# A change to a kernel

A Trainium2 kernel in raw Bass. Each change is traced through the code before it is run; then its result is given, and at the end why.

## The inputs

From the reference program:

~~~python
D_MODEL = 1024
BATCH = 1
SEQ = 512
DEPTH = 2
N_A_LAYERS = DEPTH // 2
N_B_LAYERS = DEPTH - N_A_LAYERS
HEAD_DIM = 64
RWKV_HEADS = D_MODEL // HEAD_DIM
D_DECAY_LORA = max(32, int(round(1.8 * D_MODEL ** 0.5 / 32)) * 32)
D_AAA_LORA = max(32, int(round(1.8 * D_MODEL ** 0.5 / 32)) * 32)
D_MV_LORA = max(32, int(round(1.3 * D_MODEL ** 0.5 / 32)) * 32)
D_GATE_LORA = max(32, int(round(0.6 * D_MODEL ** 0.8 / 32)) * 32)
GN_EPS = 64e-5
N_Q_HEADS = D_MODEL // HEAD_DIM
N_KV_HEADS = 2
GROUP = N_Q_HEADS // N_KV_HEADS
WINDOW = 128
BLOCK = WINDOW
FFN_DIM = 4 * D_MODEL
RMS_EPS = 1e-6
DEPTH_2 = 1
CTX_LEN = 256
GRID_W = 64
RET_W = D_MODEL // 2
RET_HEADS = 4
RET_HEAD_DIM = RET_W // RET_HEADS
FOURIER_W = D_MODEL - RET_W
FOURIER_GROUPS = 4
FOURIER_GROUP_DIM = FOURIER_W // FOURIER_GROUPS
MIX_W = RET_W + FOURIER_W
IN_W = 4 * RET_W + FOURIER_W
D_FF = ((8 * D_MODEL // 3 + 127) // 128) * 128
CONV_WIDTH = 3
CHUNK = 128
ROPE_BASE = 10000.0
NORM_EPS = 1e-6
def setup_inputs(seed=0):
    out = dict(first_inputs(seed))
    for name, value in second_inputs(seed + 1).items():
        if name != "x":
            out[name + "_2"] = value
    return out
def setup_inputs(seed=0):
    import zlib
    import numpy as np
    out = dict(_drawn_inputs(seed))
    spreads = {}
    factors = {'a_w1': 8.0,
     'a_w2': 8.0,
     'a_gn_g': 5.183,
     'a_gn_b': 4.317,
     'kv_norm': 8.0,
     'k_gain': 8.0,
     'b_q_gain': 8.0,
     'b_sinks': 96.64,
     'b_ada_2': 2.683,
     'g_mix_pre_2': 2.745,
     'g_mix_post_2': 17.422,
     'g_ffn_pre_2': 3.058,
     'g_ffn_post_2': 17.031,
     'conv_b_2': 25.625}
    for name, (base, spread) in spreads.items():
        noise = np.random.default_rng([zlib.crc32(name.encode()), seed]).standard_normal(out[name].shape)
        drawn = base * np.exp(spread * noise) if base else spread * noise
        out[name] = __import__('jax').numpy.asarray(drawn.astype(out[name].dtype))
    for name, factor in factors.items():
        out[name] = (out[name] * factor).astype(out[name].dtype)
    return out
~~~

## The kernel

This version passes the check below. Parts that the changes do not touch are left out, as marked.

~~~python
import math
from contextlib import ExitStack, contextmanager
import numpy as np
import concourse.bass as bass
from concourse import mybir
F32 = mybir.dt.float32
F32R = mybir.dt.float32r
ALU = mybir.AluOpType
ACT = mybir.ActivationFunctionType
AX = mybir.AxisListType
P = 128
C = 1024
CB = C // P
T = 512
# ... lines 15 to 20 left out
CTX = 256
RH = 4
LORA_W, LORA_A, LORA_G = 64, 64, 160
# ... lines 24 to 32 left out
    at = 0
# ... lines 34 to 53 left out
def constants():
# ... lines 55 to 81 left out
    after = np.maximum(e, 0).astype(np.float32)
    before = np.maximum(-e, 0).astype(np.float32)
# ... lines 84 to 95 left out
    dl = np.stack([np.stack([np.cos(a), -np.sin(a)]) for a in kl]) / math.sqrt(T)
    dft_l = dl.reshape(2, 2, 2, P, T // 2).transpose(3, 0, 1, 2, 4)
    f = lambda a: np.ascontiguousarray(a, np.float32)
    return {
        "k_sq": f(squares), "k_heads": f(heads), "k_tri": f(tri), "k_band": f(band),
        "k_after": f(after), "k_before": f(before), "k_cos": f(cos), "k_sin": f(sin), "k_ramp": f(ramp),
        "k_cpos": f(cpos.reshape(P, 4)), "k_dftc": f(dft_c), "k_dftl": f(dft_l),
# ... lines 103 to 105 left out
        self.sem, self.name, self.book, self.n = sem, name, book, 0
        self.first, self.marks = 0, None
    def step(self, *marks):
        self.n += 1
        for m in marks:
            self.book[self.name, m] = self.n
            if self.marks is not None:
                self.marks.append(m)
        return 1
    def at(self, what, loop=None, ago=0):
        v = what if isinstance(what, int) else self.book[self.name, what] if "built" in self.book else self.book.get((self.name, what), 1)
        if loop is None:
            return v
        per = self.book.get((self.name, "per turn", loop.name), 1)
        return loop.i * per + (v - ago * per if (self.name, what) in self.book or isinstance(what, int) else 1)
# ... lines 121 to 135 left out
def program(nc, t, out, book):
    ctx = ExitStack()
    with ctx:
        KB = 1024
        base = 16640
        def at(name, kb, shape, dt=F32):
            return nc.alloc_sbuf_tensor_at(name, [P] + list(shape), dt, offset=base + int(kb * KB))
# ... lines 143 to 151 left out
        SLOTS = 4
        raw = [at(f"raw{s}", 16 + 4 * s, [1024]) for s in range(SLOTS)]
        whi = [at(f"whi{s}", 32 + 4 * s, [1024], F32R) for s in range(SLOTS)]
# ... lines 155 to 160 left out
        PB = [ctx.enter_context(nc.psum_tensor(f"bank{i}", [P, 512], F32)) for i in range(8)]
        def sem(name):
            return ctx.enter_context(nc.semaphore(name))
        STEP = {}
        for owner, names in (
# ... lines 166 to 172 stand in the diff
                s.owner = owner
                STEP[n] = s
        @contextmanager
        def turns(eng, owner, name, n, units):
            mine = [s for s in STEP.values() if s.owner == owner]
# ... lines 178 to 186 left out
        in_c, in_k, in_v, in_tri = sem("in_c"), sem("in_k"), sem("in_v"), sem("in_tri")
        in_ctx, rc_out, rc_in = sem("in_ctx"), sem("rc_out"), sem("rc_in")
# ... lines 189 to 224 left out
        XT, SIGT = lambda8("XT", 64), at("SIGT", 64, [TB, C])
# ... lines 226 to 235 left out
        xmh = [at(f"xmh{i}", 192 + 2 * i, [T], F32R) for i in range(NR)]
        xml = [at(f"xml{i}", 192 + 6 + 2 * i, [T], F32R) for i in range(NR)]
        SQT = [at(f"sqt{i}", 192 + 2 * i, [T]) for i in range(2)]
        RS = at("RS", 204, [T])
# ... lines 240 to 252 stand in the diff
        KNF, RK = at("KNF", 204, [T]), at("RK", 204, [T])
        CXF, CSQ = at("CXF", 176, [CB, CTX]), [at(f"CSQ{i}", 184 + i, [CTX]) for i in range(CB)]
        CPT, RCF = at("CPT", 205, [CTX]), at("RCF", 204, [CTX])
        KNI, RKS = at("KNI", 204, [T]), at("RKS", 7.5, [T])
# ... lines 257 to 285 left out
        AC = 6 * C // 4
        ADW = [at(f"ADW{i}", 144 + 6 * i, [AC]) for i in range(4)]
        AX_ = 2 * C // 4
        ADS = [at("ADS0", 168, [AC]), at("ADS1", 196, [AX_])]
# ... lines 290 to 400 left out
        def chunk(c):
            return slice(c * P, (c + 1) * P)
# ... lines 403 to 408 left out
        def _(sp):
# ... lines 410 to 434 left out
            rows = lambda w, k, n0=0: w[k * P:(k + 1) * P, n0:n0 + 1024]
            for u in range(4):
                load_rkv(u)
            sp.wait_ge(STEP["act_lora"].sem, STEP["act_lora"].at(("out", CB - 1)))
            sp.dma_start(gsp.rearrange("p (a b) -> p a b", a=CB), G[:]).then_inc(spill, 16)
            sp.wait_ge(STEP["dve_prep"].sem, STEP["dve_prep"].at("rc"))
# ... lines 441 to 460 left out
            def load_turn(layer, u0, tag, n, lp):
# ... lines 462 to 465 left out
                for j in range(8):
# ... lines 467 to 469 left out
                    if layer == 1 and tag == "c" and j == 2:
# ... lines 471 to 473 left out
                        sp.dma_start(CX[:], t["ctx"]).then_inc(in_ctx, 16)
# ... lines 475 to 485 left out
            sp.dma_start(BAND[:], t["k_band"]).then_inc(in_c, 16)
# ... lines 487 to 492 left out
            for j in range(8):
                load(UCTX + j, rows(t["w_in_2"], j, 512))
            for j in range(6):
                load(UIN + j, rows(t["w_in_2"], j))
# ... lines 497 to 500 left out
            for j in range(6, 16):
                load(UIN + j, rows(t["w_in_2"], j % 8, 1024 * (j // 8)))
# ... lines 503 to 505 left out
            for j in range(8):
                load(UOUT + j, rows(t["w_out_2"], (j + 4) % 8))
# ... lines 508 to 514 left out
            for j in range(NFB):
                load(UF + 44 + j, rows(t["w_down_2"], j))
            for n in ADDED:
                m, owner = DOWN[n], STEP["pool_ret" if n < BY_POOL else "dve_ffn"]
# ... lines 519 to 522 left out
        def _(act):
            an, am, al = STEP["act_norm"], STEP["act_mix"], STEP["act_lora"]
            pn, pl = STEP["pe_norm"], STEP["pe_lora"]
            def split_hi(u, loop=None):
# ... lines 527 to 529 left out
                if gain_of(u) is None or loop is not None:
                    act.activation(whi[u % SLOTS][:, :], raw[u % SLOTS][:, :], ACT.Copy).then_inc(w_hi, 1)
                else:
                    name, kb, n = gain_of(u)
                    act.activation(whi[u % SLOTS][:, 0:n], raw[u % SLOTS][:, 0:n], ACT.Copy, scale=col(name, kb))
                    act.activation(whi[u % SLOTS][:, n:2 * n], raw[u % SLOTS][:, n:2 * n], ACT.Copy, scale=col(name, kb + 1)).then_inc(w_hi, 1)
            def norm_stats(name, xb, n=T, ready=None):
                for kb in range(CB):
# ... lines 538 to 541 left out
                    act.activation(SQT[kb % 2][:, :n], xb(kb), ACT.Square).then_inc(an.sem, an.step(("sq", name, kb)))
                act.wait_ge(pn.sem, pn.at(("sum", name, CB - 1)))
                act.activation(RS[:, :n], PB[0][:, :n], ACT.Sqrt, scale=1.0 / C, bias=small[:, 0:1]).then_inc(an.sem, an.step(("root", name)))
            act.wait_ge(STEP["dve_norm"].sem, STEP["dve_norm"].at("eps"))
# ... lines 546 to 548 left out
            dp, dm = STEP["dve_prep"], STEP["dve_mix"]
            def plain_part(n):
                mu, kb = lora_mix(n)
                if n < CB:
                    act.wait_ge(STEP["dve_norm"].sem, STEP["dve_norm"].at(("h", kb)))
# ... lines 554 to 566 stand in the diff
                    act.wait_ge(dm.sem, dm.at(("lo", v - NR)))
                act.activation(XM[v % NR][:], now(kb), ACT.Copy, scale=OMU[:, 8 * mu + kb:8 * mu + kb + 1]).then_inc(am.sem, am.step(("t", v)))
            def mix_hi(v):
                act.wait_ge(dm.sem, dm.at(("mix", v)))
# ... lines 571 to 583 stand in the diff
                mix_plain(v)
            for u in range(3):
                split_hi(u)
            for v in range(2):
                mix_hi(v)
            for q in range(3 * CB):
                m, b = q % CB, PB[4 + q % 4]
                act.wait_ge(pl.sem, pl.at(("out", q)))
                if q < CB:
                    act.activation(G[:, m, :], b[:], ACT.Copy).then_inc(al.sem, al.step(("out", q)))
                elif q < 2 * CB:
                    act.activation(SIGT[:, m // 2, m % 2 * 512:m % 2 * 512 + 512], b[:], ACT.Sigmoid).then_inc(al.sem, al.step(("out", q)))
                else:
                    act.wait_ge(al.sem, al.at(("csq", CB - 1)))
                    act.activation(AA[:, m, :], b[:], ACT.Sigmoid, bias=col("a0", m)).then_inc(al.sem, al.step(("out", q)))
            act.wait_ge(pl.sem, pl.at("ctotal"))
            act.activation(RCF[:], PB[3][:, CTX:2 * CTX], ACT.Sqrt, scale=1.0 / (32 * C), bias=small[:, 0:1]).then_inc(al.sem, al.step("croot"))
            def take(v):
# ... lines 602 to 604 left out
                for m in range(4):
                    act.wait_ge(lin.sem, lin.at(("bank", v // 8, m)))
                    act.activation((K_, R, V)[p][:, 4 * half + m, :], PB[m][:], ACT.Copy).then_inc(aprep.sem, aprep.step(("taken", v // 8, m)))
            def squares(cb):
# ... lines 609 to 611 left out
                act.activation(KSQ[cb % 4][:], K_[:, cb, :], ACT.Square, scale=col("k_k", cb)).then_inc(aprep.sem, aprep.step(("ksq", cb)))
            def exps(cb):
                p = cb % 2
                if cb >= 2:
                    act.wait_ge(dp.sem, dp.at(("done", cb - 2)))
                else:
                    act.wait_ge(dp.sem, dp.at(("km", CB - 1)))
# ... lines 619 to 644 left out
            def score_copies(j):
                for job, dst in ((2, LL[j % 4][:]), (5, VT[j % 4][:]), (6, KT[:, :, tok(j)]), (7, BT[:, :, tok(j)])):
                    act.wait_ge(STEP["pe_score"].sem, STEP["pe_score"].at((j, job)))
                    act.activation(dst, pairs(PB[job][:]), ACT.Copy).then_inc(at_.sem, at_.step((j, job)))
            def inverse_copies(g):
                for lv in range(LEVELS):
                    for x in range(2):
                        act.wait_ge(STEP["pe_inv"].sem, STEP["pe_inv"].at(("q", g, lv, x)))
                        act.activation(QS[x][:], pairs(PB[x][:]), ACT.Copy).then_inc(ai.sem, ai.step(("q", g, lv, x)))
            def recurrence_copies(g):
                for i in range(2 * CB + 2):
                    if i < 2 * CB:
# ... lines 657 to 659 left out
                        act.activation(WB[i % 2][:], PB[i % 2][:, 0:HD], ACT.Copy).then_inc(ar.sem, ar.step(("w", g, i)))
                    if i >= 2:
                        n, cb = divmod(i - 2, CB)
                        act.wait_ge(pr.sem, pr.at(("y", g, i - 2)))
                        act.activation(RT[:, cb, tok(2 * g + n)], PB[6 + i % 2][:, 0:HD], ACT.Copy).then_inc(ar.sem, ar.step())
                        act.activation(KT[:, cb, tok(2 * g + n)], PB[6 + i % 2][:, 0:HD], ACT.Square).then_inc(ar.sem, ar.step(("y", g, i - 2)))
# ... lines 666 to 683 left out
                act.activation(inh[:, cb, :], RT[:, cb, :], ACT.Copy).then_inc(ag.sem, ag.step(("hi", cb)))
# ... lines 685 to 691 left out
            pad, prt, pf = (STEP["pe_" + n] for n in ("ada", "ret", "four"))
# ... lines 693 to 696 left out
                act.activation(dst[:, kb, :], X[:, kb, :], ACT.Copy, scale=1.0 if gain is None else col(gain, kb)).then_inc(an.sem, an.step(("hi", name, kb)))
# ... lines 698 to 703 left out
                act.activation(PART[name][:], bank[:], ACT.Copy).then_inc(an.sem, an.step(("part", name)))
# ... lines 705 to 737 left out
                            act.wait_ge(pad.sem, pad.at(("rows", tag), lp))
                            act.activation(ROWS[:], PB[0][:], ACT.Copy).then_inc(aad.sem, aad.step(("rows", tag)))
# ... lines 740 to 804 left out
                        act.wait_ge(da.sem, da.at(("to", p - 2)))
# ... lines 806 to 824 left out
                    act.activation(dst[:, kb, :n], tmp[kb % 2][:, :n], ACT.Identity, bias=shift(kb)).then_inc(aad.sem, aad.step(("hi", name, kb)))
# ... lines 826 to 889 left out
            def ret_hi(h):
                act.wait_ge(drt.sem, drt.at(("n", h)))
                act.activation(inh[:, h, :], RET[h % 2][:], ACT.Copy).then_inc(art.sem, art.step(("hi", h)))
            for g in range(RH):
                if g >= 1:
                    ret_square(g - 1)
                for j in range(2):
                    act.wait_ge(pf.sem, pf.at(("ab", g, j)))
                    act.activation(FAB[:, 2 * j:2 * j + 2, :].rearrange("p a b -> p (a b)"), PB[j][:], ACT.Copy).then_inc(af.sem, af.step(("ab", g, j)))
# ... lines 899 to 906 left out
                act.activation(inh[:, 4 + g, :].rearrange("p (b a) -> p a b", a=2), PB[2][:].rearrange("p (a b) -> p a b", a=2), ACT.Copy).then_inc(af.sem, af.step(("hi", g)))
# ... lines 908 to 913 left out
            def square_at(name, pos, block_):
# ... lines 915 to 917 left out
                act.activation(SQ4[pos % 4][:], block_, ACT.Square).then_inc(an.sem, an.step(("sq", name, kb)))
            def token_root(name, bank, columns):
                act.wait_ge(pn.sem, pn.at(("sum", name, STAT_ORDER[name][CB - 1])))
                act.activation(PARTS[:], bank[:], ACT.Copy).then_inc(an.sem, an.step(("part", name)))
                act.wait_ge(pn.sem, pn.at(("total", name)))
                act.activation(RTOK[:, 0, :], columns[:, 0:TB], ACT.Sqrt, scale=1.0 / (32 * C), bias=small[:, 0:1]).then_inc(an.sem, an.step(("root", name)))
            prs = STEP["pool_ret"]
# ... lines 925 to 937 left out
            def gated(s):
# ... lines 939 to 950 left out
                for j in range(2):
                    act.wait_ge(dff.sem, dff.at(("h", name, q, j), loop))
                    act.activation(GH[:, s.at[j]], HT[j][:], ACT.Copy).then_inc(affn.sem, affn.step(("hh", name, q, j)))
# ... lines 954 to 963 left out
        def _(dve):
            dn, dm, dl = STEP["dve_norm"], STEP["dve_mix"], STEP["dve_lora"]
            an, dp = STEP["act_norm"], STEP["dve_prep"]
            def split_lo(u, loop=None):
                dve.wait_ge(w_hi, turn(u + 1, loop))
                r, h, lo = raw[u % SLOTS], whi[u % SLOTS], wlo[u % SLOTS]
                if gain_of(u) is None or loop is not None:
                    dve.tensor_tensor(lo[:, :], r[:, :], h[:, :].bitcast(F32), ALU.subtract).then_inc(w_lo, 1)
                else:
                    name, kb, n = gain_of(u)
                    dve.scalar_tensor_tensor(lo[:, 0:n], r[:, 0:n], col(name, kb), h[:, 0:n].bitcast(F32), ALU.mult, ALU.subtract)
                    dve.scalar_tensor_tensor(lo[:, n:2 * n], r[:, n:2 * n], col(name, kb + 1), h[:, n:2 * n].bitcast(F32), ALU.mult, ALU.subtract).then_inc(w_lo, 1)
# ... lines 976 to 978 left out
                return dn.n
            dve.memset(small[:, 0:1], RMS_EPS).then_inc(dn.sem, dn.step())
            dve.memset(small[:, 1:2], GN_EPS).then_inc(dn.sem, dn.step("eps"))
            dve.wait_ge(in_v, 16)
# ... lines 983 to 990 stand in the diff
            dve.memset(hidw[64:65, :], 1.0).then_inc(dp.sem, dp.step("pad rows"))
            r = rstd("n0")
            dve.wait_ge(dn.sem, r)
            def lora_part(n):
                mu, kb = lora_mix(n)
                dve.wait_ge(STEP["act_lora"].sem, STEP["act_lora"].at(("t", n)))
                dve.scalar_tensor_tensor(xl[n % CB][:], shifted(kb), col("mu", 8 * mu + kb), xl[n % CB][:], ALU.mult, ALU.add).then_inc(dl.sem, dl.step(("x", n)))
            for q in range(4):
                dve.wait_ge(in_x[q], 16)
            for kb in range(CB):
                dve.scalar_tensor_tensor(now(kb), XT[:, kb, :], col("ln_mix0", kb), RS[:, :], ALU.mult, ALU.mult).then_inc(dn.sem, dn.step(("h", kb)))
# ... lines 1002 to 1009 stand in the diff
                dve.scalar_tensor_tensor(XM[v % NR][:], shifted(kb), col("mu", 8 * mu + kb), XM[v % NR][:], ALU.mult, ALU.add).then_inc(dm.sem, dm.step(("mix", v)))
            def mix_lo(v):
                dve.wait_ge(STEP["act_mix"].sem, STEP["act_mix"].at(("hi", v)))
                dve.tensor_tensor(xml[v % NR][:], XM[v % NR][:], xmh[v % NR][:].bitcast(F32), ALU.subtract).then_inc(dm.sem, dm.step(("lo", v)))
# ... lines 1014 to 1021 left out
            def key_mod(cb):
                dve.wait_ge(aprep.sem, aprep.at(("taken", cb // 4, cb % 4)))
                dve.wait_ge(STEP["act_lora"].sem, STEP["act_lora"].at(("out", 2 * CB + cb)))
                if cb >= 1:
                    dve.wait_ge(dp.sem, dp.at(("km", cb - 1)))
                dve.tensor_scalar(T1[:], AA[:, cb, :], 1.0, col("k_a", cb), ALU.subtract, ALU.mult).then_inc(dp.sem, dp.step(("t1", cb)))
                dve.wait_ge(dp.sem, dp.at(("t1", cb)))
                dve.scalar_tensor_tensor(KM[:, cb, :], T1[:], 1.0, K_[:, cb, :], ALU.add, ALU.mult).then_inc(dp.sem, dp.step(("km", cb)))
            def key_norms():
                dve.wait_ge(aprep.sem, aprep.at("kroot"))
                dve.tensor_scalar(KNF[:], KNF[:], 1e-12, None, ALU.max).then_inc(dp.sem, dp.step("kmax"))
                dve.wait_ge(dp.sem, dp.at("kmax"))
                dve.reciprocal(KNF[:], KNF[:]).then_inc(dp.sem, dp.step("kni"))
            def key_unit(cb):
                dve.wait_ge(pp.sem, pp.at(("bc", cb // 4)))
                dve.wait_ge(dp.sem, dp.at(("km", cb)))
                dve.wait_ge(aprep.sem, aprep.at(("ksq", cb)))
                dve.scalar_tensor_tensor(K_[:, cb, :], K_[:, cb, :], col("k_k", cb), PB[4 + cb % 4][:], ALU.mult, ALU.mult).then_inc(dp.sem, dp.step(("kn", cb)))
            def key_gate(cb):
                dve.wait_ge(dp.sem, dp.at(("kn", cb)))
                dve.tensor_tensor(AA[:, cb, :], K_[:, cb, :], AA[:, cb, :], ALU.mult).then_inc(dp.sem, dp.step(("t2", cb)))
            def decayed_keys(cb):
# ... lines 1044 to 1047 left out
                dve.wait_ge(dp.sem, dp.at(("t2", cb)))
                dve.scalar_tensor_tensor(RK[:], R[:, cb, :], col("r_k", cb), KM[:, cb, :], ALU.mult, ALU.mult).then_inc(dp.sem, dp.step(("rk", cb)))
                dve.wait_ge(aprep.sem, aprep.at(("exp", 2 * cb + 1)))
                dve.wait_ge(dp.sem, dp.at(("rk", cb)))
                dve.tensor_tensor(pairs(KT[:, cb, :]), pairs(KT[:, cb, :]), E2[p][:, :, 1:HC + 1], ALU.mult).then_inc(dp.sem, dp.step())
                dve.scalar_tensor_tensor(pairs(AT[:, cb, :]), pairs(AT[:, cb, :]), -1.0, E[p][:, :, 0:HC], ALU.mult, ALU.mult).then_inc(dp.sem, dp.step())
            def decayed_rest(cb):
                p = cb % 2
                dve.tensor_tensor(pairs(RT[:, cb, :]), pairs(RT[:, cb, :]), E[p][:, :, 1:HC + 1], ALU.mult).then_inc(dp.sem, dp.step())
                dve.tensor_tensor(FS[:, cb, 0:NCH - 1].unsqueeze(2), E[p][:, 0:NCH - 1, HC:HC + 1], E2[p][:, 1:NCH, 0:1], ALU.mult).then_inc(dp.sem, dp.step())
                dve.tensor_tensor(pairs(BT[:, cb, :]), pairs(BT[:, cb, :]), E2[p][:, :, 1:HC + 1], ALU.mult).then_inc(dp.sem, dp.step(("done", cb)))
            dve.wait_ge(STEP["act_lora"].sem, STEP["act_lora"].at("croot"))
            dve.reciprocal(RCF[:], RCF[:]).then_inc(dp.sem, dp.step("rc"))
# ... lines 1061 to 1080 left out
            dve.tensor_copy(RKS[:], PB[4][:]).then_inc(dp.sem, dp.step())
# ... lines 1082 to 1084 left out
            for cb in range(CB):
                dve.wait_ge(pp.sem, pp.at(("bonus", cb)))
                dve.tensor_tensor(BO[:, cb, :], V[:, cb, :], PB[cb][:], ALU.mult).then_inc(dp.sem, dp.step(("bonus", cb)))
# ... lines 1088 to 1092 left out
            def inverse_sums(g):
                for x in range(2):
                    dve.wait_ge(STEP["pool_score"].sem, STEP["pool_score"].at(("z0", 2 * g + x)))
# ... lines 1096 to 1151 left out
                dve.wait_ge(ag.sem, ag.at(("hi", cb)))
                dve.tensor_tensor(inl[:, cb, :], RT[:, cb, :], inh[:, cb, :].bitcast(F32), ALU.subtract).then_inc(dg.sem, dg.step(("lo", cb)))
# ... lines 1154 to 1183 left out
                    dve.wait_ge(an.sem, an.at(("hi", name, kb)))
                    if gain is None:
                        dve.tensor_tensor(dst_l[:, kb, :], X[:, kb, :], dst_h[:, kb, :].bitcast(F32), ALU.subtract).then_inc(dn.sem, dn.step(("lo", name, kb)))
                    else:
                        dve.scalar_tensor_tensor(dst_l[:, kb, :], X[:, kb, :], col(gain, kb), dst_h[:, kb, :].bitcast(F32), ALU.mult, ALU.subtract).then_inc(dn.sem, dn.step(("lo", name, kb)))
            dad, drt, df, dff = (STEP["dve_" + n] for n in ("ada", "ret", "four", "ffn"))
            aad, art, af, affn = (STEP["act_" + n] for n in ("ada", "ret", "four", "ffn"))
            pad, prt, pf = (STEP["pe_" + n] for n in ("ada", "ret", "four"))
# ... lines 1192 to 1227 left out
            def mlp(layer, u0, name, at_end=None, follow=None):
# ... lines 1229 to 1232 left out
                def work(tag, u, lp):
                    nm = name + tag
                    def hidden_lo(m):
                        dve.wait_ge(amlp.sem, amlp.at(("hh", nm, m), lp))
                        dve.wait_ge(STEP["pool_mlp"].sem, STEP["pool_mlp"].at(("hs", nm, m), lp))
                        dve.tensor_tensor(hidl[:, m, :], HS[m % 4][:], hidh[:, m, :].bitcast(F32), ALU.subtract).then_inc(dmlp.sem, dmlp.step(("hl", nm, m)))
# ... lines 1239 to 1253 left out
                    for m in range(CB):
# ... lines 1255 to 1257 left out
                            dve.wait_ge(STEP["pool_mlp"].sem, STEP["pool_mlp"].at(("hs", nm, m - 4), lp))
                        dve.scalar_tensor_tensor(HR[m % 4][:], PB[m][:], 0.0, RS[:], ALU.max, ALU.mult).then_inc(dmlp.sem, dmlp.step(("r", nm, m)))
                        if layer == 1 and m == 7:
                            dve.wait_ge(pad.sem, pad.at(("columns", tag), lp))
                            cols = PB[0][:, 0:16].rearrange("p (a b) -> p a b", b=4)
                            to = lambda n, at0: slice(at0 + n * {"a": 0, "c": 3}[tag], at0 + n * {"a": 0, "c": 3}[tag] + n) if lp is None else bass.ds(lp.i * n + n + at0, n)
# ... lines 1264 to 1364 left out
                    dve.tensor_tensor(TO[p % 2][:], OR[p % 2][:], PB[7][:, 256:512], ALU.mult).then_inc(da.sem, da.step(("to", p)))
# ... lines 1366 to 1368 left out
                    dve.wait_ge(da.sem, da.at(("to", p)))
# ... lines 1370 to 1396 left out
            def modulated(name, src, gain, tmp, dst_h, dst_l, shift, n=T, scale=None, between=lambda kb: None):
                if scale is None:
                    dve.wait_ge(dn.sem, rstd(name, n))
                def lo(kb):
                    dve.wait_ge(aad.sem, aad.at(("hi", name, kb)))
                    dve.scalar_tensor_tensor(dst_l[:, kb, :n], tmp[kb % 2][:, :n], shift(kb), dst_h[:, kb, :n].bitcast(F32), ALU.add, ALU.subtract).then_inc(dad.sem, dad.step(("lo", name, kb)))
                for kb in range(CB):
                    if kb >= 2:
                        dve.wait_ge(dad.sem, dad.at(("lo", name, kb - 2)))
# ... lines 1406 to 1469 left out
                    dve.wait_ge(art.sem, art.at(("hi", h - 2)))
                    dve.wait_ge(drt.sem, drt.at(("lo", h - 2)))
# ... lines 1472 to 1482 left out
                dve.wait_ge(art.sem, art.at(("hi", h)))
                dve.tensor_tensor(inl[:, h, :], RET[h % 2][:], inh[:, h, :].bitcast(F32), ALU.subtract).then_inc(drt.sem, drt.step(("lo", h)))
            def fourier_lo(g):
                dve.wait_ge(af.sem, af.at(("hi", g)))
                pairs = lambda b: b[:, 4 + g, :].rearrange("p (b a) -> p a b", a=2)
                dve.tensor_tensor(pairs(inl), PB[2][:].rearrange("p (a b) -> p a b", a=2), pairs(inh).bitcast(F32), ALU.subtract).then_inc(df.sem, df.step(("lo", g)))
# ... lines 1489 to 1531 left out
            dve.wait_ge(STEP["pool_ret"].sem, STEP["pool_ret"].at(("x", BY_POOL - 1)))
            modulated("fp", X, GF, TQ, inh, inl, lambda kb: adac[:, 24 + kb, 0:1], scale=PB[5])
            dve.wait_ge(spill, 32)
            dve.wait_ge(dad.sem, dad.at(("lo", "fp", CB - 1)))
            taps = vec[:, COLS["conv_w"]:COLS["conv_w"] + 176].rearrange("p (a b c) -> p a b c", a=4, b=2)
            row = lambda ap: ap.rearrange("p (r w) -> p r w", w=GRID)
            def gated(s):
                q, name, loop = s.q, s.name, s.loop
                if s.before is not None:
                    dve.wait_ge(dff.sem, prior(dff, "lo", s.before, 1))
# ... lines 1542 to 1558 left out
                for j in range(2):
                    dve.wait_ge(affn.sem, affn.at(("hh", name, q, j), loop))
                    dve.tensor_tensor(GL[:, s.at[j]], HT[j][:], GH[:, s.at[j]].bitcast(F32), ALU.subtract).then_inc(dff.sem, dff.step(("lo", name, q, j)))
# ... lines 1562 to 1570 left out
        def _(pe):
            pn, pl = STEP["pe_norm"], STEP["pe_lora"]
# ... lines 1573 to 1577 left out
            def total(name, bank):
                pe.wait_ge(STEP["act_norm"].sem, STEP["act_norm"].at(("part", name)))
# ... lines 1580 to 1584 left out
            def product(o, u, wc, xh, xl_, start, stop):
                w, r = whi[u % SLOTS], wlo[u % SLOTS]
# ... lines 1587 to 1589 left out
            def token_product(o, u, wc, xh, xl_, start, stop):
                w, r = whi[u % SLOTS], wlo[u % SLOTS]
# ... lines 1592 to 1594 left out
            pe.wait_ge(in_k, 16)
            sums("n0")
            pe.wait_ge(in_c, 16 * 9)
            dl, al = STEP["dve_lora"], STEP["act_lora"]
            pe.wait_ge(STEP["act_norm"].sem, STEP["act_norm"].at(("root", "n0")))
# ... lines 1600 to 1606 stand in the diff
                g = kb % 4
                pe.matmul(PB[3][32 * g:32 * g + 32, 0:CTX], sq("ones")[:, 0:32], CSQ[kb][:], start=kb < 4, stop=kb >= 4).then_inc(pl.sem, pl.step(("csum", kb)))
            for kb in range(CB):
                n = CB + 2 * kb
                pe.wait_ge(dl.sem, dl.at(("x", n + 1)))
# ... lines 1612 to 1635 stand in the diff
            def key_sum(i):
                if i == 0:
                    pe.wait_ge(al.sem, al.at(("out", 3 * CB - 1)))
                for q in range(4):
                    pe.wait_ge(aprep.sem, aprep.at(("ksq", 4 * i + q)))
# ... lines 1641 to 1643 left out
            def key_scale(i):
                pe.wait_ge(dp.sem, dp.at("kni"))
                for q in range(4):
                    if i == 1:
                        pe.wait_ge(dp.sem, dp.at(("kn", q)))
# ... lines 1649 to 1651 left out
            def decay_sums(cb):
                for half in range(2):
                    x = 2 * cb + half
                    if x < 3:
                        pe.wait_ge(dp.sem, dp.at(("kn", CB - 1)))
                    else:
                        pe.wait_ge(aprep.sem, aprep.at(("exp", x - 3)))
                    for j in range(2):
                        mm = pe.matmul(PB[5 + x % 3][:, j * 2 * (HC + 1):(j + 1) * 2 * (HC + 1)], SIGT[:, 2 * half + j, chunk(cb)], TRI[:], start=True, stop=True)
                    mm.then_inc(pp.sem, pp.step(("csn", x)))
            def bonus_sum(cb):
                pe.wait_ge(dp.sem, dp.at(("rk", cb)))
                pe.matmul(PB[4][rows_of(cb), :], sums_of(cb), RK[:], start=cb < 4, stop=cb >= 4).then_inc(pp.sem, pp.step(("rks", cb)))
            pe.wait_ge(in_tri, 16)
            for v in range(49):
                u, k = v // 2, v % 8
                if v < 48:
                    pe.wait_ge(STEP["dve_mix"].sem, STEP["dve_mix"].at(("lo", v)))
                    pe.wait_ge(w_lo, u + 1)
                    for m in range(4):
                        if k == 0 and v > 0:
                            pe.wait_ge(aprep.sem, aprep.at(("taken", v // 8 - 1, m)))
                        elif k == 0 and m == 3:
                            pe.wait_ge(al.sem, al.at("croot"))
                        c0 = v % 2 * 512 + m * P
                        product(PB[m][:], u, slice(c0, c0 + P), xmh[v % NR][:], xml[v % NR][:], k == 0, k == 7).then_inc(
# ... lines 1678 to 1688 left out
            def score_freed(j, job):
                if j == 0:
                    pe.wait_ge(dp.sem, dp.at(("bonus", job)))
# ... lines 1692 to 1725 left out
            def inverse(g):
                for lv in range(LEVELS):
                    for x in range(2):
                        j = 2 * g + x
                        pe.wait_ge(STEP["pool_score"].sem, STEP["pool_score"].at(("lm", j, lv)))
# ... lines 1731 to 1854 left out
            pad, prt, pf = (STEP["pe_" + n] for n in ("ada", "ret", "four"))
# ... lines 1856 to 1858 left out
            def mlp(layer, u0, name, prev):
                def rooted():
                    pe.wait_ge(STEP["act_norm"].sem, STEP["act_norm"].at(("root", name)))
                def work(tag, u, lp):
# ... lines 1863 to 1870 left out
                    if layer == 1:
                        pe.wait_ge(dmlp.sem, dmlp.at(("r", nm, 0), lp))
                        pe.wait_ge(dmo.sem, dmo.at(("sum", tag, CB - 1), lp))
                        for g in range(4):
                            part = ADS[0][:, g * T:g * T + T] if g < 3 else ADS[1][:]
                            mm = pe.matmul(PB[0][32 * g:32 * g + 32, :], sq("ones")[:, 0:32], part, start=True, stop=True)
                        mm.then_inc(pad.sem, pad.step(("rows", tag)))
                        def columns():
                            pe.wait_ge(aad.sem, aad.at(("rows", tag), lp))
# ... lines 1880 to 1897 left out
                    pe.wait_ge(STEP["dve_norm"].sem, STEP["dve_norm"].at(("lo", "kv", kb)))
# ... lines 1899 to 1989 left out
                    pe.wait_ge(*((da.sem, da.at(("to", p - 1))) if p else (dk.sem, dk.at(("qn", 3)))))
# ... lines 1991 to 2015 left out
            pe.wait_ge(da.sem, da.at(("to", 15)))
# ... lines 2017 to 2022 left out
                pe.wait_ge(dad.sem, dad.at(("lo", "ctx", k)))
# ... lines 2024 to 2092 left out
                    pe.wait_ge(af.sem, af.at(("hi", g - 1)))
                    pe.wait_ge(df.sem, df.at(("lo", g - 1)))
# ... lines 2095 to 2100 left out
            def inside(h, sb):
# ... lines 2102 to 2104 left out
                pe.matmul(PB[6][:], VL[:, sb, chunk(h)], PSC[sb][:], start=sb == 0, stop=False).then_inc(prt.sem, prt.step(("i", h, sb)))
# ... lines 2106 to 2146 left out
            def token_scales(name, columns, bank, free):
                pe.wait_ge(free[0].sem, free[0].at(free[1]))
                pe.wait_ge(STEP["act_norm"].sem, STEP["act_norm"].at(("part", name)))
                for tb in range(TB):
                    mm = pe.matmul(columns[:, tb:tb + 1], PARTS[:, chunk(tb)], sq("ones")[:, 0:1], start=True, stop=True)
                mm.then_inc(pn.sem, pn.step(("total", name)))
                pe.wait_ge(STEP["dve_norm"].sem, STEP["dve_norm"].at(("rstd", name)))
                for tb in range(TB):
                    mm = pe.matmul(bank[:, chunk(tb)], RTOK[:, 1, tb:tb + 1].to_broadcast([P, P]), sq("ident"), start=True, stop=True)
                mm.then_inc(pn.sem, pn.step(("spread", name)))
            h = RH - 1
            taken = {0: (af, ("ab", h, 0)), 1: (af, ("ab", h, 1)), 2: (df, ("lo", h)), 6: (drt, ("gated", h)), 7: (drt, ("n", h))}
            taken.update({SCORE_BANK(h, sb): (drt, ("p", h, sb)) for sb in range(1, 4)})
            wide(UOUT, inh, inl, "mx", ready=[(df, ("lo",))] * 4 + [(drt, ("lo",))] * 4, free=taken, order=(4, 5, 6, 7, 0, 1, 2, 3),
# ... lines 2161 to 2166 left out
            def up_pass(s):
                for k2 in range(4):
                    pe.wait_ge(w_lo, turn(s.u0 + k2 + 1, s.loop))
                    for a in range(2):
                        for m in range(4):
                            kb, c = 2 * k2 + a, a * 512 + (m % 2) * 256 + (m // 2) * P
                            if m == 0 and s.freed is None:
                                pe.wait_ge(dad.sem, dad.at(("lo", "fp", kb)))
                            if kb == 0 and s.freed is not None:
                                pe.wait_ge(dff.sem, prior(dff, "cv", s.freed, m))
                            product(PB[4 * s.q + m][:], s.u0 + k2, slice(c, c + P), inh[:, kb, :], inl[:, kb, :], kb == 0, kb == 7).then_inc(
                                lin.sem, lin.step(("bank", s.name, s.q, m), ("used", s.u0 + k2)))
            up_passes(pe, "pe", lambda *a: None, up_pass)
            for k in range(NFB):
                if k == 0:
                    pe.wait_ge(dff.sem, dff.at(("last", ("lo", "up", 1, 1))))
                if k >= NFB - 2:
                    pe.wait_ge(dff.sem, dff.at(("lo", "up1", 0, k - NFB + 2)))
                pe.wait_ge(w_lo, UF + 44 + k + 1)
                for m in DOWN:
                    if k == 0:
                        pe.wait_ge(dff.sem, dff.at(("last", ("cv", "up", 1, m - 4)) if m >= 4 else ("cv", "up1", 0, m)))
                    product(PB[m][:], UF + 44 + k, chunk(m), GH[:, k * T:(k + 1) * T], GL[:, k * T:(k + 1) * T], k == 0, k == NFB - 1).then_inc(
                        lin.sem, lin.step(("bank", "down", m), ("used", UF + 44 + k)))
                    if k == NFB - 1 and m == 2:
                        sums_round("fo", PB[4], 0, (dff, ("fo", 4)))
            sums_round("fo", PB[4], 4)
# ... lines 2194 to 2200 stand in the diff
            def prepare(j):
                for job in (0, 1):
                    pool.wait_ge(STEP["dve_score"].sem, STEP["dve_score"].at((j, job)))
                z = GBZ[j % 4][:, :, HC:P]
                pool.tensor_tensor(z, z, every(half_of("lvl4id", 1)), ALU.add).then_inc(pc.sem, pc.step(("z0", j)))
# ... lines 2206 to 2222 left out
            def mlp(layer, name):
                def work(tag, lp):
                    nm = name + tag
                    for m in range(CB):
# ... lines 2227 to 2229 left out
                        pool.tensor_tensor(HS[m % 4][:], HR[m % 4][:], HR[m % 4][:], ALU.mult).then_inc(STEP["pool_mlp"].sem, STEP["pool_mlp"].step(("hs", nm, m)))
# ... lines 2231 to 2236 left out
            prs = STEP["pool_ret"]
# ... lines 2238 to 2243 left out
INPUTS = ["a_w_rkv", "a_wo", "mlp_w1", "mlp_w2", "w_kv", "b_wq", "b_wo", "a_w1", "a_w2", "a_a1", "a_a2", "a_g1", "a_g2",
          "w_ada_2", "w_in_2", "w_out_2", "w_up_2", "w_down_2", "ctx"]
def layout(x, a):
    f = lambda v: np.asarray(v)
    arr = {}
    blocks = lambda v: f(v).reshape(-1, P).T
    arr["x"] = np.ascontiguousarray(f(x)[0].T.reshape(CB, P, T).transpose(1, 0, 2))
    arr["ctx"] = np.ascontiguousarray(f(a["ctx_2"])[0].T.reshape(CB, P, CTX).transpose(1, 0, 2))
    twice = lambda v: np.tile(f(v).reshape(-1), 2)[:, None]
    down = lambda v: np.broadcast_to(f(v).reshape(1, -1), (P, f(v).size))
    parts = {
# ... lines 2255 to 2261 left out
        "decay": np.concatenate([down(a["ret_decay_fwd_2"][0]), down(a["ret_decay_bwd_2"][0])], 1),
# ... lines 2263 to 2265 left out
    arr["vec"] = np.ascontiguousarray(np.concatenate([f(parts[n]).astype(np.float32) for n in COLS], 1))
    assert arr["vec"].shape == (P, N_COLS)
    arr["gn_sel"] = spread(f(a["a_gn_g"][0]).reshape(CB, P))
    arr["a_w_rkv"] = f(a["a_w_rkv"])[0]
    for n in ("a_wo", "b_wq", "b_wo", "a_w1", "a_w2", "a_a1", "a_a2", "a_g1", "a_g2", "w_ada_2", "w_in_2", "w_out_2", "w_up_2", "w_down_2"):
        arr[n] = f(a[n])[0]
# ... lines 2272 to 2278 stand in the diff
    ada = arr["w_ada_2"]
    arr["w_ada_2"] = np.concatenate([ada[:, c0 + i * n:c0 + (i + 1) * n] for i in range(4) for c0, n in ((0, C // 2), (2 * C, C))], 1)
    for n in ("mlp_w1", "mlp_w2", "w_kv"):
        arr[n] = f(a[n])
    arr.update(constants())
    return {n: np.ascontiguousarray(v) for n, v in arr.items()}
def declare(nc, arr):
    t = {n: nc.dram_tensor(f"in_{n}", v.shape, mybir.dt.from_np(v.dtype), kind="ExternalInput").ap() for n, v in arr.items()}
    out = nc.dram_tensor("out_0", (P, CB, T), F32, kind="ExternalOutput").ap()
    return t, out
def kernel(x, **a):
    import concourse.bacc as bacc
    from concourse.bass_utils import run_bass_kernel_spmd
    arr = layout(x, a)
    book = {}
    for _ in range(2):
        nc = bacc.Bacc("TRN2", target_bir_lowering=False, num_devices=1)
        t, out = declare(nc, arr)
        program(nc, t, out, book)
        book["built"] = True
    r = run_bass_kernel_spmd(nc, [{f"in_{n}": v for n, v in arr.items()}], core_ids=[0])
    y = r.results[0]["out_0"]
    return np.ascontiguousarray(y.transpose(1, 0, 2).reshape(C, T).T)[None]
~~~

## The check

Each version is built for the chip and then run in the instruction-level simulator with its race detector on. The run must end, and the outputs must be finite and agree with the reference within bounds. A version can fail by a data race, a semaphore race, a deadlock, NaN or inf, wrong values, a read of memory that it has not written, or a refusal by the build. The simulator fills memory that was never written with NaN and refuses most reads of bytes that still belong to an earlier tile. The race detector takes semaphore waits and drains, with what follows from them, as order. Queue order serves between TensorE's matmuls and transposes, except in the row-tile case below; on another engine it does not order a compute instruction's write after an earlier compute instruction's read, whatever the distance. It also counts as data races, when nothing orders them, two engines on one PSUM bank and 32-partition quadrant, reads included; two matmuls from different row tiles of one tiling mode into one bank and quadrant; and two Pool instructions in which different Q7 cores both read or both write the same 16 partitions, the cores being counted from each operand's start partition. A wait on an engine's compute instruction covers its earlier compute instructions. Most reads of SBUF or PSUM bytes last written under another tensor's name are refused, padding included.

## Change 1, to the kernel above

~~~diff
--- before.py
+++ after.py
@@ -166,7 +166,7 @@
             ("pe", "pe_lin pe_norm pe_lora pe_prep pe_score pe_inv pe_tok pe_rec pe_gn pe_kv pe_att pe_ada pe_ret pe_four"),
             ("act", "act_norm act_mix act_lora act_prep act_inv act_tok act_rec act_gn act_mlp act_kv act_att act_ada act_ret act_four act_ffn"),
             ("dve", "dve_norm dve_mix dve_lora dve_prep dve_score dve_inv dve_rec dve_gn dve_mlp dve_kv dve_att dve_mod dve_ada dve_ret dve_four dve_ffn"),
-            ("pool", "pool_prep pool_score pool_mlp pool_gn pool_ret"),
+            ("pool", "pool_prep pool_lora pool_score pool_mlp pool_gn pool_ret"),
         ):
             for n in names.split():
                 s = Steps(sem(n), n, book)
@@ -240,13 +240,14 @@
         XM = [at(f"XM{i}", 96.25 + 2 * i, [T]) for i in range(NR)]
         lw1 = at("lw1", 112.25, [CB, LORA_W])
         la1 = at("la1", 114.25, [CB, LORA_A])
-        lg1 = at("lg1", 116.25, [CB, LORA_G])
-        lw2 = at("lw2", 121.25, [C])
-        la2 = at("la2", 125.25, [C])
-        lg2a = at("lg2a", 129.25, [C])
-        lg2b = at("lg2b", 133.25, [C])
+        lg1 = at("lg1", 116.25, [CB, 2 * P])
+        low2 = {n: (at(f"l{n}2" if n[0] != "g" else f"lg2{n[1]}", kb, [C]), at(f"l{n}_hi", hi, [C], F32R), at(f"l{n}_lo", kb, [C], F32R))
+                for n, kb, hi in (("w", 124.25, 44), ("a", 128.25, 60), ("ga", 132.25, 64), ("gb", 136.25, 68))}
+        lw2, la2, lg2a, lg2b = (low2[n][0] for n in ("w", "a", "ga", "gb"))
         xl = [at(f"xl{i}", 160 + 2 * i, [T]) for i in range(8)]
         hidg0, hidg1, hidw, hida = (at(f"hid{i}", 104.25 + 2 * i, [T]) for i in range(4))
+        hid2 = {n: (f, at(f"{n}_xh", kb, [T], F32R), at(f"{n}_xl", kb + 2, [T], F32R))
+                for n, f, kb in (("ga", hidg0, 72), ("gb", hidg1, 76), ("w", hidw, 160), ("a", hida, 164))}
         RT, KT, AT, BT = R, KM, K_, AA
         KSQ, T1 = [at(f"KSQ{p}", 102.25 + 2 * p, [T]) for p in range(4)], at("T1", 7.5, [T])
         E, E2 = ([at(f"{n}_{p}", kb + 2.03125 * p, [NCH, HC + 1]) for p in range(2)] for n, kb in (("E", 102.25), ("E2", 106.3125)))
@@ -554,13 +555,35 @@
                 else:
                     act.wait_ge(pl.sem, pl.at(("used", n - CB)))
                 act.activation(xl[n % CB][:], now(kb), ACT.Copy, scale=OMU[:, 8 * mu + kb:8 * mu + kb + 1]).then_inc(al.sem, al.step(("t", n)))
-            for n in range(2 * CB):
+            def weight_hi(n):
+                raw_, hi, _ = low2[n]
+                if n[0] == "g":
+                    act.wait_ge(STEP["dve_norm"].sem, STEP["dve_norm"].at(("h", CB - 1)))
+                act.activation(hi[:], raw_[:], ACT.Copy).then_inc(al.sem, al.step(("whi", n)))
+            def hidden_hi(n, rows):
+                f, hi, _ = hid2[n]
+                act.wait_ge(al.sem, al.at(rows))
+                act.activation(hi[:], f[:], ACT.Copy).then_inc(al.sem, al.step(("hhi", n)))
+            for n in range(CB):
                 plain_part(n)
-            act.wait_ge(in_ctx, 16)
-            for kb in range(CB):
-                act.activation(CSQ[kb][:], CXF[:, kb, :], ACT.Square).then_inc(al.sem, al.step(("csq", kb)))
+            act.wait_ge(in_c, 16 * 9)
+            for n in range(CB, 2 * CB):
+                plain_part(n)
+                if n % 2 == 0:
+                    weight_hi(("w", "a", "ga", "gb")[(n - CB) // 2])
+                if n == 11:
+                    act.wait_ge(in_ctx, 16)
+                if n >= 11 and n < 15:
+                    for kb in (2 * n - 22, 2 * n - 21):
+                        act.activation(CSQ[kb][:], CXF[:, kb, :], ACT.Square).then_inc(al.sem, al.step(("csq", kb)))
             for n in range(2 * CB, 3 * CB):
                 plain_part(n)
+                if n == 2 * CB + 4:
+                    act.wait_ge(pl.sem, pl.at(("hid", "g")))
+                    act.activation(hidg0[:], PB[0][:], ACT.Sigmoid).then_inc(al.sem, al.step("hidg0"))
+                    act.activation(hidg1[:], PB[1][:], ACT.Sigmoid).then_inc(al.sem, al.step("hidg"))
+                    hidden_hi("ga", "hidg0")
+                    hidden_hi("gb", "hidg")
             def mix_plain(v):
                 mu, kb = (1, 0, 2)[v // 16], v % 8
                 if v >= NR:
@@ -571,13 +594,12 @@
                 if v >= NR:
                     act.wait_ge(lin.sem, lin.at(("turn", v - NR)))
                 act.activation(xmh[v % NR][:], XM[v % NR][:], ACT.Copy).then_inc(am.sem, am.step(("hi", v)))
-            act.wait_ge(pl.sem, pl.at(("hid", "g")))
-            act.activation(hidg0[:], PB[0][:], ACT.Sigmoid).then_inc(al.sem, al.step())
-            act.activation(hidg1[0:LORA_G - P, :], PB[1][0:LORA_G - P, :], ACT.Sigmoid).then_inc(al.sem, al.step("hidg"))
             act.wait_ge(pl.sem, pl.at(("hid", "wa")))
             act.wait_ge(STEP["dve_prep"].sem, STEP["dve_prep"].at("pad rows"))
-            act.activation(hidw[0:LORA_W, :], PB[2][0:LORA_W, :], ACT.Tanh).then_inc(al.sem, al.step())
-            act.activation(hida[LORA_W:P, :], PB[2][LORA_W:P, :], ACT.Copy).then_inc(al.sem, al.step("hidwa"))
+            act.activation(hidw[0:LORA_W, :], PB[2][0:LORA_W, :], ACT.Tanh).then_inc(al.sem, al.step("hidw"))
+            act.activation(hida[LORA_W:P, :], PB[2][LORA_W:P, :], ACT.Copy).then_inc(al.sem, al.step("hida"))
+            hidden_hi("w", "hidw")
+            hidden_hi("a", "hida")
             act.wait_ge(pl.sem, pl.at(("csum", CB - 1)))
             act.activation(CPT[:], PB[3][:, 0:CTX], ACT.Copy).then_inc(al.sem, al.step("cpart"))
             for v in range(NR):
@@ -983,8 +1005,6 @@
             mu48 = vec[:, COLS["mu"]:COLS["mu"] + 48]
             dve.tensor_scalar(OMU[:], mu48, -1.0, 1.0, ALU.mult, ALU.add).then_inc(dn.sem, dn.step())
             dve.memset(H[:, :, 0:1], 0.0).then_inc(dn.sem, dn.step())
-            dve.memset(hidg1[32:64, :], 0.0).then_inc(dp.sem, dp.step())
-            dve.memset(hidg1[64:P, :], 0.0).then_inc(dp.sem, dp.step())
             dve.memset(hida[0:64, :], 0.0).then_inc(dp.sem, dp.step())
             dve.memset(hidw[64:P, :], 0.0).then_inc(dp.sem, dp.step("zero rows"))
             dve.wait_ge(dp.sem, dp.at("zero rows"))
@@ -1002,8 +1022,17 @@
                 if kb >= 1:
                     lora_part(kb - 1)
             lora_part(CB - 1)
+            def hidden_lo(n, rows=slice(0, P)):
+                f, hi, lo = hid2[n]
+                dve.wait_ge(STEP["act_lora"].sem, STEP["act_lora"].at(("hhi", n)))
+                dve.tensor_tensor((hi if n == "gb" else lo)[rows, :], f[rows, :], hi[rows, :].bitcast(F32), ALU.subtract).then_inc(dl.sem, dl.step(("hlo", n)))
             for n in range(CB, 3 * CB):
                 lora_part(n)
+                if n == 3 * CB - 2:
+                    hidden_lo("ga")
+                    hidden_lo("gb", slice(64, 96))
+            hidden_lo("w")
+            hidden_lo("a")
             def mix(v):
                 mu, kb = (1, 0, 2)[v // 16], v % 8
                 dve.wait_ge(STEP["act_mix"].sem, STEP["act_mix"].at(("t", v)))
@@ -1600,7 +1629,7 @@
             for kb in range(CB):
                 pe.wait_ge(dl.sem, dl.at(("x", kb)))
                 pe.matmul(PB[0][:], lg1[:, kb, 0:P], xl[kb][:], start=kb == 0, stop=kb == CB - 1)
-                pe.matmul(PB[1][0:LORA_G - P, :], lg1[:, kb, P:LORA_G], xl[kb][:], start=kb == 0, stop=kb == CB - 1).then_inc(
+                pe.matmul(PB[1][:], lg1[:, kb, P:2 * P], xl[kb][:], start=kb == 0, stop=kb == CB - 1).then_inc(
                     pl.sem, pl.step(("used", kb), ("hid", "g")))
             for kb in range(CB):
                 pe.wait_ge(al.sem, al.at(("csq", kb)))
@@ -1612,24 +1641,36 @@
                 pe.matmul(PB[2][0:LORA_W, :], lw1[:, kb, :], xl[n % CB][:], start=kb == 0, stop=kb == CB - 1)
                 pe.matmul(PB[2][LORA_W:P, :], la1[:, kb, :], xl[(n + 1) % CB][:], start=kb == 0, stop=kb == CB - 1).then_inc(
                     pl.sem, pl.step(("used", n), ("used", n + 1), ("hid", "wa")))
-            pe.wait_ge(STEP["dve_prep"].sem, STEP["dve_prep"].at("pad rows"))
-            pe.wait_ge(al.sem, al.at("hidg"))
+            lo_ = STEP["pool_lora"]
+            def three(o, stationary, moving):
+                pe.matmul(o, stationary[0], moving[0], start=True, stop=False)
+                pe.matmul(o, stationary[0], moving[1], start=False, stop=False)
+                return pe.matmul(o, stationary[1], moving[0], start=False, stop=True)
+            def pieces(pair, part):
+                return [x[:, part] for x in pair[1:]]
+            pe.wait_ge(lo_.sem, lo_.at("gb"))
+            pe.wait_ge(dl.sem, dl.at(("hlo", "gb")))
+            every_token = slice(0, T)
             for q in range(3 * CB):
                 m, o = q % CB, PB[4 + q % 4][:]
                 if q == CB + 4:
                     pe.wait_ge(al.sem, al.at("cpart"))
                     pe.matmul(PB[3][:, CTX:2 * CTX], sq("ones"), CPT[:], start=True, stop=True).then_inc(pl.sem, pl.step("ctotal"))
                 if q == CB:
-                    pe.wait_ge(al.sem, al.at("hidwa"))
+                    pe.wait_ge(dl.sem, dl.at(("hlo", "w")))
+                if q == 2 * CB:
+                    pe.wait_ge(dl.sem, dl.at(("hlo", "a")))
                 if q >= 4:
                     pe.wait_ge(al.sem, al.at(("out", q - 4)))
                 if q < CB:
-                    pe.matmul(o, lg2a[:, chunk(m)], hidg0[:], start=True, stop=False)
-                    mm = pe.matmul(o, lg2b[:, chunk(m)], hidg1[:], start=False, stop=True)
+                    pe.matmul(o, low2["gb"][1][:, chunk(m)], hid2["gb"][1][:], start=True, stop=False)
+                    pe.matmul(o, low2["ga"][1][:, chunk(m)], hid2["ga"][1][:], start=False, stop=False)
+                    pe.matmul(o, low2["ga"][1][:, chunk(m)], hid2["ga"][2][:], start=False, stop=False)
+                    mm = pe.matmul(o, low2["ga"][2][:, chunk(m)], hid2["ga"][1][:], start=False, stop=True)
                 elif q < 2 * CB:
-                    mm = pe.matmul(o, hidw[:, chunk(m // 2)], lw2[:, m % 2 * 512:m % 2 * 512 + 512], start=True, stop=True)
+                    mm = three(o, pieces(hid2["w"], chunk(m // 2)), pieces(low2["w"], slice(m % 2 * 512, m % 2 * 512 + 512)))
                 else:
-                    mm = pe.matmul(o, la2[:, chunk(m)], hida[:], start=True, stop=True)
+                    mm = three(o, pieces(low2["a"], chunk(m)), pieces(hid2["a"], every_token))
                 mm.then_inc(pl.sem, pl.step(("out", q)))
             pp, ps, pi, pt, pr, pg = (STEP["pe_" + n] for n in ("prep", "score", "inv", "tok", "rec", "gn"))
             aprep, dp = STEP["act_prep"], STEP["dve_prep"]
@@ -2194,7 +2235,15 @@
             token_scales("fo", PB[5], PB[6], (dff, ("fo", 7)))
         @block.gpsimd
         def _(pool):
-            pz = STEP["pool_prep"]
+            plo = STEP["pool_lora"]
+            for n in ("w", "a", "ga", "gb"):
+                f, hi, lo = low2[n]
+                rows = slice(0, P) if n != "gb" else slice(32, 64)
+                to = lo if n != "gb" else hi
+                pool.wait_ge(STEP["act_lora"].sem, STEP["act_lora"].at(("whi", n)))
+                if n == "gb":
+                    pool.wait_ge(plo.sem, plo.at("ga"))
+                pool.tensor_tensor(to[rows, :], f[rows, :], hi[rows, :].bitcast(F32), ALU.subtract).then_inc(plo.sem, plo.step(n))
             pool.drain().then_inc(phase, 1)
             pool.wait_ge(phase, phase_done("pool"))
             pc = STEP["pool_score"]
@@ -2272,7 +2321,11 @@
     lora = np.zeros((4, P, C), np.float32)
     lora[0, :LORA_W], lora[0, LORA_W] = arr["a_w2"], f(a["a_w0"])[0]
     lora[1, LORA_W:] = arr["a_a2"]
-    lora[2:].reshape(2 * P, C)[:LORA_G] = arr["a_g2"]
+    lora[2] = arr["a_g2"][:P]
+    for i in range(3):
+        lora[3, 32 * i:32 * i + 32] = arr["a_g2"][P:]
+    tail = f(a["a_g1"])[0][:, P:]
+    arr["a_g1"] = np.concatenate([f(a["a_g1"])[0][:, :P], tail, tail, tail, np.zeros_like(tail)], 1)
     arr["a_w2"], arr["a_a2"], arr["a_g2"] = lora[0], lora[1], lora[2:].reshape(2 * P, C)
     up = arr["w_up_2"].reshape(CB // 2, 2, P, 2, NFB // 2, 256)
     arr["w_up_2"] = up.transpose(4, 0, 2, 1, 3, 5).reshape(-1, 1024)
~~~

### Trace

1. Hunks in order.
- STEP gains `pool_lora`.
- `lg1` grows to [8, 256], 116.25 to 124.25 KB. `low2` holds raw, hi and lo for w, a, ga and gb; `hid2` holds hi and lo of the hidden rows.
- ACT adds `weight_hi` and `hidden_hi`, a wait on `in_c`, and spreads the `CSQ` squares over the turns.
- ACT's gate sigmoids move into turn 20, and `hidg1` becomes 128 rows.
- DVE drops the `hidg1` memsets and adds `hidden_lo`.
- PE writes all of PB[1], and forms the outputs in banks 4 to 7 from F32R pieces.
- Pool makes the weight remainders, and `pz` goes.
- `layout` repeats the 32-column tail three times and pads it.

2. Sizes. `lg1` is 8*256*4 = 8 KiB, so it ends at 124.25, where `lw2` starts. The four raw weights of 4 KiB end at 140.25; `ADW` starts at 144. On the host `a_g1` becomes 128 + 3*32 + 32 = 256 columns, and `a_g2` stays 256 rows. The DMA lines for these are left out, so their slicing is not visible.

3. Is the packed gate tail the right algebra? In gb, weight rows 0-31 are hi, 32-63 become lo through Pool's `rows = ... slice(32, 64)`, 64-95 are hi, and 96-127 are zero. Hidden rows are hi, hi, lo (`slice(64, 96)`), and sigmoid(0) = 0.5. The sum is hi·hi + lo·hi + hi·lo + 0. The ga part has the same three products as separate matmuls. Only the first of the four has `start=True` and only the last `stop=True`. The algebra closes.

4. The others: `three(o, stationary, moving)` gives s0·m0, s0·m1, s1·m0. For w the stationary pair is the hidden one and the moving pair a 512-column half of the weight; for a they swap. `hidw` row 64 is one, so its hi is exact and its lo is zero; the bias row `a_w0` keeps both its parts. Right.

5. Does `lo` at the raw address lose data? `l{n}_lo` starts at the same KB as the raw. ACT reads raw in `weight_hi`; Pool waits for `("whi", n)`, reads raw and hi, and writes lo elementwise over raw. PE then reads lo under lo's own name. For gb the lo buffer is never written, and PE never reads `low2["gb"][2]` either. Likewise `hid2["gb"][2]` is unused.

6. The hi places. ga and gb lie at 64 to 72 and the gate hidden pieces at 72 to 80, all over `XT`. The last printed readers of `XT` are DVE's eight `("h", kb)` instructions. `weight_hi("ga")` waits for `("h", CB - 1)`, which covers them; `hidden_hi("ga")` comes later on ACT. DVE's own write at 74 follows `("hhi", "ga")`, hence ACT's wait on h, hence its own reads. ACT's squares of `XT` precede `root`, on which DVE's h depends.

7. `SIGT` also starts at 64. ACT writes it first at q = 8, after `pl.at(("out", 8))`; all gate matmuls are q = 0 to 7, earlier on PE. Pool's and DVE's accesses there precede PE's waits on `gb` and `("hlo", "gb")`. Closed by that chain.

8. w hi at 44 is `whi[3]`, and a hi at 60 would be `wlo[3]` if wlo follows at 48 (its line is left out). The prologue splits only u = 0, 1, 2. ACT's split of u = 3 can come only after the loop of 24 outputs, each with a wait on `("out", q)`. DVE's `split_lo(3)` waits for that split through `w_hi`. PE is past both by then.

9. w and a hidden pieces at 160 to 168 cover xl[0] to xl[3]. ACT waits for `("hid", "wa")`, whose last increment is the pair n = 22, 23; all xl reads are done. DVE's writes wait for `hhi`. Could `G` lie there, being written during q < 8 while these pieces live? The address of `G` is in left-out lines, so this stays unseen and is not counted as a fault.

10. Deadlock by hand. PE's gate sums need x 0..7, which ACT and DVE finish with nothing from PE but its `n0` sums, issued earlier. ACT turns 8 to 14 need used 0..6, from those sums. The squares come at n = 11 (0, 1), 12 (2, 3), 13 (4, 5), 14 (6, 7): all eight, as PE's `csum` needs. n = 15 needs used 7. n = 16 needs used 8, from the first pair, needing x 9. At n = 20 ACT needs used 12, from pair 12, 13, then `("hid", "g")`, long done. DVE's x 20, 21 and 22 need ACT turns 20 to 22, which need used 12 to 14, so x 15 at most. Then `hidden_lo("ga")` finds `hhi` already issued ahead of turn 21. x 23 follows, `("hid", "wa")` fires, then `hhi` w and a, then the DVE remainders, then the mixes. PE's q = 8 and 16 waits sit behind these and nothing there waits for PE outputs. No cycle.

11. Waits of removed blocks. The `pad rows` wait left PE, but PE no longer reads `hidw` or `hida`; ACT keeps that wait before its reads. `hidg1` needs no memset, as all 128 rows of PB[1] are written by the matmul and by the sigmoid. The `cpart` wait at q = 12 is kept. The bank reuse wait `("out", q - 4)` is kept.

12. Pool. w, a and ga use all cores on their own partitions. gb starts at partition 32, so core 0 serves 32-47, which core 2 served in ga: a clash under the check. `pool.wait_ge(plo.sem, plo.at("ga"))` stands before it, and `pool.drain()` follows. The Trainium skill's GPSIMD page says consecutive Pool instructions are no barrier between cores; these waits supply one. All operands are SBUF. DVE's gb slice starts both inputs at 64, one quadrant.

13. ACT reads weights only after `in_c >= 144`, the count on which PE relied before reading the same weights. Nine loads fill it; BAND's increment on the same semaphore comes far later in SP's program. PE's reads of hi need ACT: Pool's `gb` step follows all four `whi` steps, and `lo_.at("gb")` also covers w, a and ga.

14. Later overwriting. K_, R and V are taken after ACT has seen out 23; KSQ at 102.25 over the hidden floats likewise, and DVE's reads of those floats precede PE's waits on `hlo`. `pz` has no other use in printed lines. F32R outputs are written under F32R names and read back by `.bitcast(F32)` as elsewhere; no printed rule bars Pool from it.

15. Weighing: no fault is found on the printed lines. What remains is the unseen placement of `G`, the bytes from 137.25 to 140.25 and the `lg1` load. The riskiest new access is Pool's in-place gb remainder with its shifted cores, closed by `pool.wait_ge(plo.sem, plo.at("ga"))`; next is the reuse of `XT`, closed by the wait on `("h", CB - 1)`. The forecast is that the version passes.

Verdict before the run: it passes the check (chance of passing: 77 in 100).

### Result

The version passed the check. It also gave the right result on a Trainium2 chip.

## Why change 1 passed

A near version failed with a data race:

~~~text
RaceCondition: Serialization hazard (Pool instruction with Q7 core 2 reading SBUF partitions 32-47 then Pool instruction with Q7 core 0 reading SBUF partitions 32-47): the earlier instruction is Pool instruction #8 and engine Pool is only synchronized with Pool instructions through #4 when the current instruction issues; two Q7 cores both reading, or both writing, the same 16 SBUF partitions at the same time can corrupt data and hang the Pool engine (seen on trn2 hardware). Make the Pool engine wait for the earlier instruction's completion before it issues the current one.
Earlier instruction:
[cut]
~~~

From that version to this one:

~~~diff
--- before.py
+++ after.py
@@ -2242,4 +2242,6 @@
                 to = lo if n != "gb" else hi
                 pool.wait_ge(STEP["act_lora"].sem, STEP["act_lora"].at(("whi", n)))
+                if n == "gb":
+                    pool.wait_ge(plo.sem, plo.at("ga"))
                 pool.tensor_tensor(to[rows, :], f[rows, :], hi[rows, :].bitcast(F32), ALU.subtract).then_inc(plo.sem, plo.step(n))
             pool.drain().then_inc(phase, 1)
~~~

The gate tail packs three products into one 128-row operand, so the "gb" remainder covers only rows 32 to 63: `rows = slice(0, P) if n != "gb" else slice(32, 64)`. The settled rule for Pool is that Q7 cores count from the operand's start partition. In "ga", which starts at 0, core 2 serves partitions 32-47; in "gb", which starts at 32, core 0 serves them. The GPSIMD page of the Trainium skill says consecutive Pool instructions are no barrier between cores and asks for a wait on the producer's completion semaphore.

The line that keeps it right is `pool.wait_ge(plo.sem, plo.at("ga"))`, which holds "gb" until "ga" completes. The near version lacks only that line and its `if`. Its message names a Q7 core 2 read and then a Q7 core 0 read of partitions 32-47, with Pool synchronized only through #4 while the earlier instruction is #8. The message's instruction lines are cut, but the later one is the "gb" `pool.tensor_tensor`, the only Pool instruction before `pool.drain()` that starts at partition 32, and the earlier one is "ga" or one before it, which the wait on "ga" covers too. The wait on `("whi", n)` orders Pool after ACT, not after Pool's own "ga". The message says such an overlap can corrupt data and hang the engine on trn2; no run of the near version on a chip is shown.

The trace in hindsight. The forecast was right. Step 12 decided it: it derived core 0 against core 2 on partitions 32-47 and closed it with the "ga" wait, the pair that the near version's message reports. Steps 2, 8, 9 and 13 rested partly on left-out lines: the loads of `lg1` and the weights, the address of `wlo`, the place of `G`, and the nine loads behind `in_c`. Step 14 accepted Pool's F32R outputs on the absence of a printed rule. The pass settles these for the simulator's check, and the right result on a chip agrees for the run made.

To carry over. When a Pool instruction on a shifted partition slice follows one that starts elsewhere, map the Q7 cores from each operand's start partition; where different cores both read or both write the same 16 partitions, look for a Pool wait that covers the earlier instruction's completion, or an explicit Pool drain between them.
